# A change to a kernel

A Trainium2 kernel in raw Bass. Each change is traced through the code before it is run; then its result is given, and at the end why.

## The inputs

From the reference program:

~~~python
D_MODEL = 1024
BATCH = 1
SEQ = 512
DEPTH = 1
HEAD_DIM = 64
DSA_HEADS = 8
DIFF_HEADS = 4
DIFF_DIM = 64
IDX_HEADS = 8
IDX_DIM = 64
TOPK_MAX = 256
D_FF = 4 * D_MODEL
ROPE_THETA = 10000.0
EPS = 1e-6
Q_BLOCK = 128
NEG = -1e30
DSA_W = DSA_HEADS * HEAD_DIM
DIFF_W = DIFF_HEADS * 2 * DIFF_DIM
MIX_W = DSA_W + DIFF_W
IN_SIZES = (DSA_W, DSA_W, DSA_W,
            IDX_HEADS * IDX_DIM, IDX_DIM, IDX_HEADS,
            DIFF_W, DIFF_W, DIFF_W)
IN_COLS = int(sum(IN_SIZES))
SPLIT_POINTS = tuple(int(v) for v in np.cumsum(IN_SIZES)[:-1])
f32 = jnp.float32
N_HEADS_ATTN = 8
N_KV_HEADS = 2
HEAD_DIM_ATTN = 64
ATTN_GROUP = N_HEADS_ATTN // N_KV_HEADS
WINDOW = 128
ATTN_BLOCK = WINDOW
N_REL_BUCKETS = 32
REL_MAX_DISTANCE = 128
N_HEADS_MLSTM = 4
HEAD_DIM_MLSTM = 128
MLSTM_CHUNK = 64
CONV_WIDTH = 5
ATTN_Q_W = N_HEADS_ATTN * HEAD_DIM_ATTN
ATTN_KV_W = N_KV_HEADS * HEAD_DIM_ATTN
MLSTM_W = N_HEADS_MLSTM * HEAD_DIM_MLSTM
MLSTM_GATE_W = 2 * 2 * N_HEADS_MLSTM
def setup_inputs(seed=0):
    out = dict(first_inputs(seed))
    for name, value in second_inputs(seed + 1).items():
        if name != "x":
            out[name + "_2"] = value
    return out
def setup_inputs(seed=0):
    import zlib
    import numpy as np
    out = dict(_drawn_inputs(seed))
    spreads = {}
    factors = {'g_post_mix': 2.721,
     'g_pre_mlp': 2.857,
     'g_post_mlp': 2.903,
     'lambda_q1': 8.0,
     'norm1_g_2': 8.0,
     'attn_q_gain_2': 8.0,
     'attn_k_gain_2': 8.0,
     'attn_sink_2': 8.0,
     'rel_bias_table_2': 2.926,
     'mlstm_conv_b_2': 64.0,
     'mlstm_out_gain_2': 8.0,
     'merge_b_2': 8.0,
     'norm2_g_2': 4.714,
     'b_router_group_2': 5.27,
     'b_router_expert_2': 7.163}
    for name, (base, spread) in spreads.items():
        noise = np.random.default_rng([zlib.crc32(name.encode()), seed]).standard_normal(out[name].shape)
        drawn = base * np.exp(spread * noise) if base else spread * noise
        out[name] = __import__('jax').numpy.asarray(drawn.astype(out[name].dtype))
    for name, factor in factors.items():
        out[name] = (out[name] * factor).astype(out[name].dtype)
    return out
~~~

## The kernel

This version passes the check below. Parts that the changes do not touch are left out, as marked.

~~~python
import math
from contextlib import ExitStack
import numpy as np
import concourse.bass as bass
from concourse import mybir
F32 = mybir.dt.float32
I32 = mybir.dt.int32
ALU = mybir.AluOpType
ACT = mybir.ActivationFunctionType
AX = mybir.AxisListType
P = 128
D = 1024
SEQ = 512
NT = SEQ // P
KT = D // P
# ... lines 16 to 25 left out
CONV = 5
DM = 128
MROWS = 36
NE, NG, EPG = 32, 4, 8
# ... lines 30 to 36 stand in the diff
QA, KA, VA, QI, KI, WI, QD, KD, VD = 0, 512, 1024, 1536, 2048, 2112, 2120, 2632, 3144
QA2, KVA2, QM, KM, VM, OM, GM, MG = 0, 512, 768, 1280, 1792, 2304, 2816, 2832
def build(nc, io, out):
    ctx = ExitStack()
    with ctx:
        def sb(name, shape, dt=F32):
            return ctx.enter_context(nc.sbuf_tensor(name, shape, dt))
        def sem(name):
            return ctx.enter_context(nc.semaphore(name))
        ps = ctx.enter_context(nc.psum_tensor("ps", [P, 8, 512], F32))
        W = sb("W", [P, 6 * 4096])
        ring = [W[:, s * 4096:(s + 1) * 4096] for s in range(2)]
        R = W[:, 2 * 4096:]
        expert_w = [[W[:, (3 * s + j) * 4096:(3 * s + j + 1) * 4096] for j in range(3)] for s in (1, 0)]
        x = sb("x", [P, NT, D])
        hT = sb("hT", [P, KT, SEQ])
        mix = sb("mix", [P, NT, D])
        yT = sb("yT", [P, KT, SEQ])
        cbuf = sb("cbuf", [P, 8 * 516])
        stage = sb("stage", [P, 2, D])
        smb = sb("smb", [P, 4, 512])
        ptb = sb("ptb", [P, 2, 512])
        gb = sb("gb", [P, D])
        ident = sb("ident", [P, P])
# ... lines 61 to 64 left out
        gcol = sb("gcol", [P, 6, 8])
        small = sb("small", [P, 640])
        cur = [0]
        def col(n):
            a = cur[0]
            cur[0] += n
            assert cur[0] <= 640
# ... lines 72 to 112 left out
        selr = yT[0:MROWS, 6:8, :].rearrange("p a (r m) -> p (a r) m", m=P)
        onehot = smb[0:NE, 0, :]
# ... lines 115 to 120 stand in the diff
        gateb = sb("gateb", [P, 16])
        sink = sb("sink", [P, 8])
        gqk = sb("gqk", [P, 2])
        mergeb = sb("mergeb", [P, 16])
# ... lines 125 to 132 stand in the diff
        lg = cbuf[:, 0:NT * (NG + NE)].rearrange("p (i c) -> p i c", i=NT)
        msel = cbuf[:, 256:256 + 3 * NT * NE].rearrange("p (q i e) -> p q i e", q=3, i=NT)
# ... lines 135 to 142 left out
        iti = mix[:, 0, 0:P].bitcast(I32)
        rtw = ptb[:, :, :].rearrange("p a b -> p (a b)")
        rcur = [0]
        def work(*shape):
            n = int(np.prod(shape))
            a = rcur[0]
            rcur[0] += n
            assert rcur[0] <= 1024
            v = rtw[:, a:a + n]
            names = "abc"[:len(shape)]
            if len(shape) == 1:
                return v
            return v.rearrange(f"p ({' '.join(names)}) -> p {' '.join(names)}", **dict(zip(names, shape)))
        r_place = work(8)
        r_gm, r_low, r_v1, r_v2, r_dv, r_x2 = (work(NT) for _ in range(6))
        r_gd, r_ge, r_eq4, r_hg = (work(NT, NG) for _ in range(4))
        r_e, r_e2, r_eq8, r_h1, r_h2 = (work(NT, EPG) for _ in range(5))
        r_sel = work(NT, EPG, NG)
        r_off, r_rank, r_row = work(NE), work(NT, NE), work(NT, NE)
        r_ov, r_t, r_cum = work(NE), work(NE), work(NE)
        jw = smb[0:1, 3, :]
# ... lines 164 to 169 left out
        j_le = smb[0:1, 2, 0:MAXJOBS * NE].rearrange("p (j e) -> p j e", e=NE)
        xs = mix[:, 0:2, :]
        ys = mix[:, 2:4, :]
        xsT = yTw[:, 0:16 * BLK].rearrange("p (s k t) -> p s k t", s=2, k=KT)
        hTe = yTw[:, 16 * BLK:24 * BLK].rearrange("p (s k t) -> p s k t", s=2, k=4)
        sg = yTw[:, 24 * BLK:32 * BLK].rearrange("p (s k t) -> p s k t", s=2, k=4)
        yg = [hT[:, :, :].rearrange("p (a c) t -> p a (c t)", a=4), expert_w[0][0].rearrange("p (a c) -> p a c", a=4)]
# ... lines 177 to 179 left out
        w1, w2 = io["w_in"][0], io["w_in_2"][0]
# ... lines 181 to 185 left out
        chunks += [cols_of(io["w_out"][0], 512 * h, 512) for h in range(2)]
# ... lines 187 to 193 left out
        def ring_view(c, k, n):
            return ring[c % 2][:, 0:k * n].rearrange("p (k n) -> p k n", k=k)
        def gates_view(c):
            return ring[c % 2][:, KT * 256:KT * 272].rearrange("p (k n) -> p k n", k=KT)
        const_ready = sem("const_ready")
        zero_ready = sem("zero_ready")
# ... lines 200 to 206 stand in the diff
        dv = sem("dv")
        ac = sem("ac")
        sumsq_done, std_done = sem("sumsq_done"), sem("std_done")
        turn_src, turn_done, turn_evac = sem("turn_src"), sem("turn_done"), sem("turn_evac")
# ... lines 211 to 238 left out
        gate_done, gate_sig, u_done = sem("gate_done"), sem("gate_sig"), sem("u_done")
        logits_done, lg_ready, r_exp, r_exp_done = (
            sem("logits_done"), sem("lg_ready"), sem("r_exp"), sem("r_exp_done"))
# ... lines 242 to 248 stand in the diff
        wu_load = [sem(f"wu_load{s}") for s in range(2)]
        wd_load = [sem(f"wd_load{s}") for s in range(2)]
# ... lines 251 to 257 left out
        y_gather = [[sem(f"y_gather{c}_{i}") for i in range(NT)] for c in range(2)]
# ... lines 259 to 261 left out
        N_IDX_FROM = len(G1)
        for chunk, dst in ((2, qdT), (3, kdT)):
            G1 += [("rope", chunk, c, dst[:, c, :]) for c in range(4)]
        G1 += [("val", 4, i, vd[:, i, :]) for i in range(NT)]
        for chunk, dst in ((5, qaT), (6, kaT)):
            G1 += [("rope", chunk, c, dst[:, c, :]) for c in range(4)]
# ... lines 268 to 275 left out
        IDX = [(i, h) for i in range(1, NT) for h in range(8)]
        def idx_part(g):
            n = 3 * (g - N_IDX_FROM)
            return list(enumerate(IDX))[n:n + 3] if n >= 0 else []
        IDX_END = N_IDX_FROM + len(IDX) // 3
# ... lines 281 to 323 left out
        for half in range(2):
# ... lines 325 to 334 left out
        T_PRE, T_MIX, T_MLP, T_N1, T_BR, T_N2 = range(6)
# ... lines 336 to 338 left out
        def _(sp):
            for i in range(NT):
                sp.dma_start(x[:, i, :], io["x"][0, i * P:(i + 1) * P, :]).then_inc(x_load[i], 16)
            def load(c, src):
# ... lines 343 to 345 left out
                sp.dma_start(ring_view(c, k, n), src).then_inc(ring_load[c % 2], 16)
# ... lines 347 to 381 left out
            sp.wait_ge(turn_evac, 40)
# ... lines 383 to 389 left out
            for i in range(NT):
                sp.wait_ge(turn_src, 4 * NORM[T_N2] + i + 1)
# ... lines 392 to 412 left out
        def _(pool):
            step = [0]
            def then(ins):
                step[0] += 1
                ins.then_inc(zero_ready, 1)
                pool.wait_ge(zero_ready, step[0])
            for t, v in ((ident, 0.0), (cmask, 0.0), (fmask, 0.0), (ones, 0.0)):
                then(pool.memset(t[:, :], v))
            then(pool.affine_select(out=ident[:, :], in_=ident[:, :], compare_op=ALU.not_equal, fill=1.0,
                                    base=0, pattern=[[-1, P]], channel_multiplier=1))
            then(pool.affine_select(out=cmask[:, 384:512], in_=cmask[:, 384:512], compare_op=ALU.is_ge, fill=NEG,
                                    base=0, pattern=[[-1, P]], channel_multiplier=1))
            then(pool.affine_select(out=fmask[:, :], in_=fmask[:, :], compare_op=ALU.is_ge, fill=NEG,
                                    base=0, pattern=[[1, P]], channel_multiplier=-1))
            for r in range(2):
                then(pool.memset(ones[64 * r:64 * r + 64, 64 * r:64 * r + 64], 1.0))
            then(pool.iota(iti[:, :], pattern=[[1, P]], base=0, channel_multiplier=0))
            then(pool.tensor_copy(iot[:, :], iti[:, :]))
# ... lines 431 to 436 stand in the diff
                           cmask[0:BLK, 0:256].unsqueeze(1).broadcast_to([BLK, 4 * MAXJOBS, 256])).then_inc(y_zero, 16)
            pool.dma_start(gb[:, :], io["g_post_mlp"].partition_broadcast(P).rearrange("p o d -> p (o d)")).then_inc(gb_load, 16)
# ... lines 439 to 441 left out
            for dr in range(2):
                then(pool.affine_select(out=selr[:, 4 * dr:4 * dr + 4, :], in_=selr[:, 4 * dr:4 * dr + 4, :],
                                        compare_op=ALU.not_equal, fill=1.0, base=-32 * dr,
                                        pattern=[[-1, 4], [0, P]], channel_multiplier=1))
# ... lines 446 to 448 left out
            pool.wait_ge(bline_store, 16)
            skew = bass.AP(tensor=l_dram.tensor, offset=P - 1, ap=[[511, P], [P * 512, 8], [1, 3 * P]])
# ... lines 451 to 464 stand in the diff
                pool.wait_ge(h_store[s], 16 * (NT // 2))
            def fetch(e, s):
# ... lines 467 to 495 left out
        def _(pe):
            free_when = {}
            def take(*banks):
                for b in banks:
                    if b in free_when:
                        pe.wait_ge(*free_when.pop(b))
            pe.wait_ge(const_ready, 1)
            turns = [0]
            def turn(n, tiles=range(NT)):
                for i in tiles:
                    src = (mix if n in (T_MIX, T_BR) else None)
                    if n in NORM:
                        pe.wait_ge(turn_src, 4 * NORM[n] + i + 1)
                    elif n == T_MIX:
                        pe.wait_ge(o_evac, 2 * i + 2)
                    else:
                        pe.wait_ge(o_evac, 2 * NT + i + 1)
                        pe.wait_ge(mnorm_done, i + 1)
                    for half in range(2):
                        b = (2 * i + half) % 4
                        take(b)
                        for k in range(4):
                            f = (4 * half + k) * P
                            t = src[:, i, f:f + P] if src is not None else stage[:, i % 2, f:f + P]
                            ins = pe.transpose(ps[:, b, k * P:(k + 1) * P], t, ident[:, :])
                        ins.then_inc(turn_done, 1)
                        turns[0] += 1
                        free_when[b] = (turn_evac, turns[0])
# ... lines 524 to 526 left out
                if c != chunk_seen[0]:
                    pe.wait_ge(ring_load[c % 2], 16 * (c // 2 + 1))
                    chunk_seen[0] = c
# ... lines 530 to 535 stand in the diff
            for g, (kind, c, j, _) in enumerate(G1):
                bank = 4 + g % 4
                use_chunk(c)
                if kind in ("rope", "ki"):
                    ropes += 1
                    n = P if kind == "rope" else HD
                    group(bank, rope_done, ropes)
                    wv = ring_view(c, KT, 512 if kind == "rope" else 72)
                    for k in range(KT):
                        ins = pe.matmul(ps[0:n, bank, :], wv[:, k, j * P:j * P + n], hT[:, k, :],
                                        start=(k == 0), stop=(k == KT - 1))
                elif kind == "val":
                    vals += 1
                    group(bank, val_done, vals)
                    wv = ring_view(c, KT, 512)
                    for k in range(KT):
                        ins = pe.matmul(ps[:, bank, :], hT[:, k, j * P:(j + 1) * P], wv[:, k, :],
                                        start=(k == 0), stop=(k == KT - 1))
                else:
                    group(bank, wi_done, 1)
                    wv = ring_view(c, KT, 72)
                    for i in range(NT):
                        for k in range(KT):
                            ins = pe.matmul(ps[:, bank, 8 * i:8 * i + 8], hT[:, k, i * P:(i + 1) * P],
                                            wv[:, k, HD:72], start=(k == 0), stop=(k == KT - 1))
                ins.then_inc(proj_done, 1)
                if idx_part(g):
                    pe.wait_ge(rope_done, 5)
                    pe.wait_ge(ki_dup, 1)
                    for q, (i, h) in idx_part(g):
                        group(q % 4, relu_done, q + 1)
# ... lines 567 to 569 left out
            def attention(us):
                us = list(us)
                def scores(un):
                    for c, (q, k, _) in enumerate(un["maps"]):
                        m = un["m"] + c
                        group(m % 4, masked, m + 1)
                        pe.matmul(ps[:, m % 4, 0:un["w"]], q, k, start=True, stop=True).then_inc(score_done, 1)
                def turn_probs(un):
# ... lines 578 to 583 left out
                    group(4 + u % 2, pt_ready, u + 1)
                    for k in range(un["w"] // P):
                        ins = pe.transpose(ps[:, 4 + u % 2, k * P:(k + 1) * P], smb[:, m % 4, k * P:(k + 1) * P],
                                           ident[:, :])
                    ins.then_inc(probT_done, 1)
                def values(un):
# ... lines 590 to 592 left out
                    if un["h"] == 0:
                        group(bank, o_evac, un["g"] + 1)
# ... lines 595 to 610 left out
            turn(T_MIX)
            ydone = [0]
            def token_out(c0, nchunk, lhs, when, n):
                for half in range(2):
                    for q in range(nchunk):
                        c = c0 + half * nchunk + q
                        use_chunk(c)
                        for i in range(NT):
# ... lines 619 to 621 left out
                            for k in range(8):
                                ins = pe.matmul(ps[:, bank, :], lhs(8 * q + k, i), ring_view(c, KT, 512)[:, k, :],
                                                start=(q == 0 and k == 0), stop=(q == nchunk - 1 and k == 7))
                            if q == nchunk - 1:
                                ydone[0] += 1
                                ins.then_inc(y_done, 1)
                                free_when[bank] = when(i, half)
                                if half == 1 and i >= 2:
# ... lines 630 to 636 stand in the diff
            take(4, 5, 6, 7)
            with pe.Fori(0, 4) as it:
                for s in range(2):
                    pe.wait_ge(ring_load[s], it * 16 + 16 * ((C_UP + s) // 2 + 1))
                    for j in range(4):
                        f = 4 * s + j
                        pe.wait_ge(up_free, it * 8 + (f + 1))
                        for k in range(KT):
                            ins = pe.matmul(ps[:, 4 + f % 4, :], ring_view(s, KT, 512)[:, k, j * P:(j + 1) * P],
                                            hT[:, k, :], start=(k == 0), stop=(k == KT - 1))
# ... lines 647 to 649 left out
            pe.wait_ge(turn_evac, 32)
# ... lines 651 to 653 left out
            free_when[0] = (bline_ready, 1)
            count = dict(conv=0, vm=0, qn=0, om=0)
            pending = []
            def norm_sums():
# ... lines 658 to 661 left out
                group(b, hstd_done, q)
                pe.matmul(ps[:, b, :], ones[:, :], stage[:, 0, (q % 2) * 512:(q % 2) * 512 + 512],
                          start=True, stop=True).then_inc(ssb_done, 1)
            for g, (kind, c, j) in enumerate(G2):
# ... lines 666 to 668 left out
                if kind == "gates":
                    pe.wait_ge(gates_load, 16)
                    group(bank, gates_raw, 1)
                    for i in range(NT):
                        for k in range(KT):
                            ins = pe.matmul(ps[:, bank, 16 * i:16 * i + 16], hT[:, k, i * P:(i + 1) * P],
                                            gates_view(c)[:, k, :], start=(k == 0), stop=(k == KT - 1))
                elif kind in ("conv", "qnorm", "knorm", "om"):
                    if kind == "conv":
                        count["conv"] += 1
                        group(bank, conv_in, count["conv"])
                    elif kind == "om":
                        count["om"] += 1
                        group(bank, sig_done, count["om"])
# ... lines 683 to 707 left out
            for kind in range(2):
# ... lines 709 to 712 left out
                free_when[kind] = (grow_evac, kind + 1)
# ... lines 714 to 717 left out
            for kind in range(2):
                for i in range(NT):
                    n = kind * NT + i
                    ins = pe.transpose(ps[:, 2, n * MROWS:(n + 1) * MROWS], rows[0:MROWS, kind, i * P:(i + 1) * P],
                                       ident[0:MROWS, 0:MROWS])
# ... lines 723 to 727 left out
            def bcast_m(r):
                h, dr = r // 2, r % 2
                group(4 + r % 2, wexp_done, 7 * (r + 1))
                pe.matmul(ps[:, 4 + r % 2, :], selr[:, dr * 4 + h, :], rows[0:MROWS, 3, :],
                          start=True, stop=True).then_inc(mb_done, 1)
            def qk(h):
                for j in range(NT):
                    group(j, sw_done, 4 * (2 * h + 2))
# ... lines 736 to 738 left out
            def num(r):
                h, dr = r // 2, r % 2
                pe.wait_ge(sw_done, 4 * (r + 1))
                group(6, hsum_done, r + 1)
                group(7, hsum_done, r + 1)
# ... lines 744 to 756 left out
            for r in range(8):
                if r % 2 and r < 7:
                    qk(r // 2 + 1)
# ... lines 760 to 779 stand in the diff
                pe.wait_ge(branch_load, 16 * (half + 1))
                for j in range(4):
                    for br_ in range(2):
                        bank = (2 * bo + br_) % 4
                        group(bank, u_done, bo + 1)
                        for k in range(4):
                            ins = pe.matmul(ps[:, bank, :],
                                            ring[c % 2][:, br_ * 2048 + k * 512 + j * P:br_ * 2048 + k * 512 + (j + 1) * P],
                                            yT[:, 4 * br_ + k, :], start=(k == 0), stop=(k == 3))
                    bo += 1
                    ins.then_inc(y_done, 1)
                ydone[0] += 4
# ... lines 792 to 805 stand in the diff
                    pe.matmul(ps[:, 5, i * NE:(i + 1) * NE], ltri if j == i else allone, msel[:, 2, j, :],
                              start=(j == 0), stop=(j == i))
# ... lines 808 to 818 left out
            def turn_tokens(src, ready_sem):
                for k in range(KT):
                    ins = pe.transpose(ps[:, k // 4, (k % 4) * BLK:(k % 4 + 1) * BLK],
                                       src[:, k * P:(k + 1) * P], ident[0:BLK, 0:BLK])
                ins.then_inc(ready_sem, 1)
            wviews = [[expert_w[s][j].rearrange("p (k n) -> p k n", k=k) for j, k in enumerate((8, 8, 4))] for s in range(2)]
            def products(s, part, bank):
                for j in range(4):
                    for k in range(KT):
                        ins = pe.matmul(ps[:, bank, j * BLK:(j + 1) * BLK], wviews[s][part][:, k, j * P:(j + 1) * P],
                                        xsT[:, s, k, :], start=(k == 0), stop=(k == KT - 1))
# ... lines 830 to 881 left out
        def _(act):
            steps = [0]
            def then(ins):
                steps[0] += 1
                ins.then_inc(ac, 1)
                act.wait_ge(ac, steps[0])
            def bcast(src):
                return src.partition_broadcast(P)
            smalls = []
# ... lines 891 to 915 stand in the diff
            assert len(smalls) == N_SMALL, len(smalls)
            def sumsq(i, src, out_col, done, n_done):
                act.activation(ptb[:, :, :], src, ACT.Square, accum_out=out_col).then_inc(done, 1)
                act.wait_ge(done, n_done)
            def norm(n, i):
# ... lines 921 to 923 left out
                else:
                    act.wait_ge(x_ready, {T_MLP: 0, T_N1: 4, T_N2: 12}[n] + i + 1)
# ... lines 926 to 947 left out
            for g, (kind, _, _, dst) in enumerate(G1):
# ... lines 949 to 961 left out
                elif kind == "val":
                    act.wait_ge(proj_done, g + 1)
                    act.activation(dst, ps[:, bank, :], ACT.Copy).then_inc(val_done, 1)
# ... lines 965 to 971 left out
            def attention(us):
                us = list(us)
                def exps(un):
                    for c in range(len(un["maps"])):
# ... lines 976 to 980 left out
                        row = smb[:, m % 4, 0:un["w"]]
# ... lines 982 to 1012 left out
            with act.Fori(0, 4) as it:
                for f in range(8):
                    act.wait_ge(up_done, it * 8 + (f + 1))
                    act.activation(smb[:, f % 4, :], ps[:, 4 + f % 4, :], ACT.Relu).then_inc(up_relu, 1)
            act.wait_ge(up_free, FT + 4)
            act.dma_start(onehot, io["bucket_onehot"]).then_inc(onehot_load, 16)
            act.dma_start(wmask, io["window_mask"]).then_inc(onehot_load, 16)
            y_norm_then(1, T_N1)
            convs = vms = qn = oms = 0
            def silu(c):
                act.wait_ge(conv_done, c + 1)
                act.activation(qkT[:, c, :], qkT[:, c, :], ACT.Silu, bias=convb[:, c:c + 1]).then_inc(qk_ready, 1)
# ... lines 1025 to 1030 left out
            for g, (kind, _, c) in enumerate(G2):
                g += len(G1)
                bank = 4 + g % 4
                src = ps[:, bank, :]
# ... lines 1035 to 1043 left out
                if kind == "conv":
                    act.activation(convin[:, convs, 2:514], src, ACT.Copy).then_inc(conv_in, 1)
# ... lines 1046 to 1054 left out
                elif kind in ("qnorm", "knorm"):
# ... lines 1056 to 1058 left out
                    act.activation(stage[:, 0, (qn % 2) * 512:(qn % 2) * 512 + 512], src, ACT.Square).then_inc(sq_done, 1)
                    if qn >= 2:
                        head_std(qn - 1)
                elif kind == "va2":
                    act.activation(va2[:, :, :].rearrange("p i c -> p (i c)"), src, ACT.Copy).then_inc(va2_done, 1)
# ... lines 1064 to 1067 left out
                else:
                    act.activation(sigT[:, c, :], src, ACT.Sigmoid).then_inc(sig_done, 1)
# ... lines 1070 to 1089 left out
            for a in range(NT + 1):
                if a < NT:
                    if a >= 2:
                        act.wait_ge(mss_done, a - 1)
                    act.activation(stage[:, a % 2, 0:512], mix[:, a, 512:1024], ACT.Square).then_inc(msq_done, 1)
                if a >= 1:
                    act.wait_ge(mss_done, a)
                    at = 16 + 4 * (a - 1)
                    act.activation(hstd[:, at:at + 4], hss[:, at:at + 4], ACT.Sqrt, bias=epsc[:, 0:1], scale=1.0 / DM
                                   ).then_inc(mstd_done, 1)
            gs = 0
            for half in range(2):
                for br_ in range(2):
                    for j in range(4):
                        bank = 4 + gs % 4
                        gs += 1
                        act.wait_ge(proj_done, len(G1) + len(G2) + gs)
# ... lines 1107 to 1109 left out
                        act.activation(gates[:, br_, j, :], ps[:, bank, :], ACT.Sigmoid, bias=mergeb[:, b_:b_ + 1]
                                       ).then_inc(gate_sig, 1)
# ... lines 1112 to 1151 left out
        def _(dve):
            steps = [0]
            def then(ins):
                steps[0] += 1
                ins.then_inc(dv, 1)
                dve.wait_ge(dv, steps[0])
            def bc(col_, n):
                return col_.unsqueeze(len(col_.shape)).broadcast_to(list(col_.shape) + [n])
            turned = [0]
            def take_turned(n, i):
                for half in range(2):
# ... lines 1163 to 1165 left out
                    src = ps[:, (2 * i + half) % 4, :].rearrange("p (k t) -> p k t", k=4)
                    dst = (yT if n == T_BR else hT)[:, 4 * half:4 * half + 4, i * P:(i + 1) * P]
                    if n == T_N2 or (n == T_BR and half == 0):
                        dve.tensor_copy(dst, src).then_inc(turn_evac, 1)
                    elif n == T_BR:
                        then(dve.tensor_tensor(dst, src, bc(gcol[:, 4, 4:8], P), ALU.mult))
                        dve.tensor_tensor(dst, dst, sigT[:, :, i * P:(i + 1) * P], ALU.mult).then_inc(turn_evac, 1)
                    else:
                        gi = {T_PRE: 0, T_MIX: 1, T_MLP: 2, T_N1: 3}[n]
                        dve.tensor_tensor(dst, src, bc(gcol[:, gi, 4 * half:4 * half + 4], P), ALU.mult
                                          ).then_inc(turn_evac, 1)
            def norm_stage(n, i):
# ... lines 1178 to 1180 left out
                if i >= 2:
                    dve.wait_ge(turn_done, 8 * n + 2 * (i - 2) + 2)
                    if n == T_N2:
                        dve.wait_ge(h_store[i % 2], 16 * (i // 2))
                if n == T_N2:
# ... lines 1186 to 1196 left out
            def add_normed(e, n, i):
# ... lines 1198 to 1204 left out
                                              scalar=rsty[:, q:q + 1], in1=gb[:, :].rearrange("p (a b) -> p a b", a=2),
                                              op0=ALU.mult, op1=ALU.mult))
# ... lines 1207 to 1213 stand in the diff
            for n in range(2):
                then(dve.tensor_tensor_reduce(lam_in[:, 2 * n, :], lam_in[:, 2 * n, :], lam_in[:, 2 * n + 1, :],
# ... lines 1216 to 1220 left out
            def take_steps():
                for i in range(1, NT):
                    row = idx_s[:, i - 1, 0:(i + 1) * P]
                    for q in range(TOPK // 8):
                        then(dve.max(m8, row))
                        then(dve.match_replace(row, m8, row, TAKEN))
                        if q == TOPK // 8 - 1:
                            then(dve.tensor_scalar(dmask[:, i - 1, 0:(i + 1) * P], row, TAKEN, NEG,
# ... lines 1229 to 1232 left out
            for g, (kind, _, _, dst) in enumerate(G1):
                bank = 4 + g % 4
                if kind in ("rope", "ki"):
                    n = P if kind == "rope" else HD
                    d_ = dst if kind == "rope" else kiT[0:HD, :]
# ... lines 1238 to 1247 left out
                if idx_part(g):
                    dve.wait_ge(wi_done, 1)
                    for q, (i, h) in idx_part(g):
                        w = (i + 1) * P
                        dve.wait_ge(relu_done, q + 1)
                        row = idx_s[:, i - 1, 0:w]
                        if h == 0:
                            dve.tensor_scalar(row, rbuf[:, q % 2, 0:w], wi[:, i, h:h + 1], None, ALU.mult
                                              ).then_inc(comb_done, 1)
                        else:
                            dve.wait_ge(comb_done, q)
                            dve.scalar_tensor_tensor(out=row, in0=rbuf[:, q % 2, 0:w], scalar=wi[:, i, h:h + 1],
                                                     in1=row, op0=ALU.mult, op1=ALU.add).then_inc(comb_done, 1)
                        if h == 7:
                            dve.wait_ge(comb_done, q + 1)
                            then(dve.tensor_scalar(row, row, IDX_SCALE, None, ALU.mult))
# ... lines 1264 to 1271 stand in the diff
            def attention(us):
                us = list(us)
                def scores(un):
                    w = un["w"]
                    for c, (_, _, mask) in enumerate(un["maps"]):
# ... lines 1277 to 1280 left out
                        dve.tensor_tensor_reduce(smb[:, m % 4, 0:w], ps[:, m % 4, 0:w], mask, 1.0, LOWEST,
# ... lines 1282 to 1289 left out
                def difference(un):
# ... lines 1291 to 1294 left out
                    a_, b_ = smb[:, m % 4, 0:un["w"]], smb[:, (m + 1) % 4, 0:un["w"]]
# ... lines 1296 to 1298 left out
                def outputs(un):
# ... lines 1300 to 1306 left out
                    dve.tensor_tensor(mix[:, i, 0:512].rearrange("p (h e) -> p h e", h=8),
# ... lines 1308 to 1344 left out
            with dve.Fori(0, 4) as it:
                for f in range(8):
                    dve.wait_ge(up_relu, it * 8 + (f + 1))
                    dve.tensor_tensor(uT[:, bass.ds(it * 8 + f, 1), :], smb[:, f % 4:f % 4 + 1, :],
                                      smb[:, f % 4:f % 4 + 1, :], ALU.mult).then_inc(up_free, 1)
# ... lines 1350 to 1448 left out
            def head_sum(r):
# ... lines 1450 to 1457 left out
                at = slice(512 + h * DM, 512 + (h + 1) * DM)
                for b_ in range(2):
                    dst = mix[:, 2 * b_:2 * b_ + 2, at]
# ... lines 1461 to 1479 left out
            for a in range(NT + 1):
                if a < NT:
                    dve.wait_ge(msq_done, a + 1)
                    at = 16 + 4 * a
                    dve.tensor_reduce(hss[:, at:at + 4], stage[:, a % 2, 0:512].rearrange("p (h e) -> p h e", h=4),
                                      AX.X, ALU.add).then_inc(mss_done, 1)
                if a >= 1:
                    i = a - 1
                    at = 16 + 4 * i
# ... lines 1489 to 1491 left out
                    dve.tensor_tensor(mv, mv, bc(hrs[:, at:at + 4], DM), ALU.mult).then_inc(mnorm_done, 1)
# ... lines 1493 to 1495 left out
            for half in range(2):
                for j in range(4):
                    bo = 4 * half + j
                    dve.wait_ge(y_done, 16 + bo + 1)
                    dve.wait_ge(gate_sig, 8 * half + 4 + j + 1)
# ... lines 1501 to 1504 left out
            def add_half(half, i):
                dve.wait_ge(y_done, 24 + 4 * half + i + 1)
                at = x[:, i, half * 512:(half + 1) * 512]
                dve.tensor_tensor(at, at, ps[:, 2 * i + half, :], ALU.add).then_inc(x_ready, 1)
# ... lines 1509 to 1511 left out
            for a in range(NT + 2):
                if a < NT:
                    add_half(1, a)
                if 0 <= a - 1 < NT:
                    norm_stage(T_N2, a - 1)
                if 0 <= a - 2:
                    take_turned(T_N2, a - 2)
            dve.wait_ge(logits_done, 1)
            nall = NG + NE
            then(dve.tensor_tensor(lg[:, :, :], ps[:, 4, 0:NT * nall].rearrange("p (i c) -> p i c", i=NT),
                                   br[:, :].unsqueeze(1).broadcast_to([P, NT, nall]), ALU.add))
            gl = lg[:, :, 0:NG]
            el = lg[:, :, NG:nall].rearrange("p i (g e) -> p i e g", g=NG)
# ... lines 1525 to 1532 left out
            first_best(gl, NG, r_gm, r_eq4, r_low, r_hg)
            dve.tensor_tensor(r_gd, gl, bc(r_gm, NG), ALU.subtract).then_inc(r_exp, 1)
            then(dve.tensor_tensor(r_sel, el, r_hg.unsqueeze(2).broadcast_to([P, NT, EPG, NG]), ALU.mult))
# ... lines 1536 to 1541 left out
            for c, hot in enumerate((r_h1, r_h2)):
                ins = dve.tensor_tensor(msel[:, c, :, :].rearrange("p i (g e) -> p i g e", g=NG),
                                        r_hg.unsqueeze(3).broadcast_to([P, NT, NG, EPG]),
                                        hot.unsqueeze(2).broadcast_to([P, NT, NG, EPG]), ALU.mult)
# ... lines 1546 to 1548 left out
            then(dve.tensor_reduce(r_gm, r_ge, AX.X, ALU.add))
            then(dve.reciprocal(r_gm, r_gm))
            then(dve.tensor_scalar(r_low, r_x2, 1.0, None, ALU.add))
# ... lines 1552 to 1557 stand in the diff
            for k in range(2, NBLK):
                then(dve.tensor_scalar(r_t, cnt, float(k * BLK), None, ALU.is_gt))
# ... lines 1560 to 1567 left out
            then(dve.tensor_scalar(over, ranks, float(BLK), None, ALU.is_ge))
# ... lines 1569 to 1577 left out
            then(dve.tensor_tensor(from_block, bc(rows8, BLOCKS), block_tok[:, 0:1, :].broadcast_to(all_blocks), ALU.is_ge))
# ... lines 1579 to 1581 left out
            for c in range(2):
                at = block_tok[:, NT * c:NT * (c + 1), :]
                dve.tensor_tensor(at, at, bc(tokid[:, :], BLOCKS), ALU.mult)
# ... lines 1585 to 1650 left out
def kernel(**inputs):
# ... lines 1652 to 1654 left out
    arrays, io = {}, {}
    given = {name: np.ascontiguousarray(inputs[name]) for name in _INS}
    for name, a in {**given, **shape_constants()}.items():
        arrays[f"in_{name}"] = a
        io[name] = nc.dram_tensor(f"in_{name}", a.shape, mybir.dt.from_np(a.dtype), kind="ExternalInput").ap()
# ... lines 1660 to 1663 left out
~~~

## The check

Each version is built for the chip and then run in the instruction-level simulator with its race detector on. The run must end, and the outputs must be finite and agree with the reference within bounds. A version can fail by a data race, a semaphore race, a deadlock, NaN or inf, wrong values, a read of memory that it has not written, or a refusal by the build. The simulator fills memory that was never written with NaN and refuses most reads of bytes that still belong to an earlier tile.

## Change 1, to the kernel above

~~~diff
--- before.py
+++ after.py
@@ -30,7 +30,7 @@
 DE = 512
 BLK = 96
 NBLK = -(-SEQ // BLK)
-N_SMALL = 26
+N_SMALL = 15
 MAXJOBS = 2 * SEQ // BLK
 BLOCKS = NE + MAXJOBS
 ROWS = BLOCKS * BLK
@@ -115,6 +115,11 @@
         wmask = smb[0:8, 1, :]
         bline = smb[0:8, 2, :]
         colsb = gw[3].rearrange("p (q i r) -> p q i r", q=2, i=NT)
+        VECS = (("g_pre_mix", "(k p) -> k p"), ("g_pre_mlp", "(k p) -> k p"), ("norm1_g_2", "(k p) -> k p"),
+                ("mlstm_out_gain_2", "h p -> h p"), ("g_diff_sub", "(k p) -> k p"), ("mlstm_conv_b_2", "(k p) -> k p"),
+                ("merge_b_2", "(k p) -> k p"), ("mlstm_conv_w_2", "w (k p) -> (w k) p"))
+        N_VECS = 3 * KT + 4 + 1 + 8 + 16 + 8 * CONV
+        vec_rows = mix[0:N_VECS, 1, 0:P]
         mden = sb("mden", [P, 4, 4])
         convw = sb("convw", [P, 8, CONV])
         convb = sb("convb", [P, 8])
@@ -125,8 +130,7 @@
         btab = sb("btab", [NE, 8])
         yTw = yT[:, :, :].rearrange("p a b -> p (a b)")
         late = 32 * BLK
-        wr = yTw[:, late:late + KT * (NG + NE)].rearrange("p (k e) -> p k e", k=KT)
-        late += KT * (NG + NE)
+        wr = smb[:, 0, 0:KT * (NG + NE)].rearrange("p (k e) -> p k e", k=KT)
         ltri = yTw[:, late:late + P]
         allone = yTw[:, late + P:late + 2 * P]
         br = sb("br", [P, NG + NE])
@@ -200,7 +204,7 @@
         x_load = [sem(f"x_load{i}") for i in range(NT)]
         small_load = sem("small_load")
         gb_load = sem("gb_load")
-        gain_load = sem("gain_load")
+        gain_load, vecs_done, vecs_taken = sem("gain_load"), sem("vecs_done"), sem("vecs_taken")
         ring_load = [sem(f"ring_load{s}") for s in range(2)]
         branch_load, gates_load = sem("branch_load"), sem("gates_load")
         down_used = sem("down_used")
@@ -242,7 +246,7 @@
         h_store = [sem(f"h_store{s}") for s in range(2)]
         sel_ready, rank_done, slots_ready, y_zero = (
             sem("sel_ready"), sem("rank_done"), sem("slots_ready"), sem("y_zero"))
-        wr_load = sem("wr_load")
+        wr_load, masks_ready = sem("wr_load"), sem("masks_ready")
         fetches = sem("fetches")
         idT_done, ids_ready, job_ready = sem("idT_done"), sem("ids_ready"), sem("job_ready")
         wg_load = [sem(f"wg_load{s}") for s in range(2)]
@@ -431,6 +435,7 @@
             then(pool.iota(iti[:, 0:NT], pattern=[[P, NT]], base=0, channel_multiplier=1))
             then(pool.tensor_copy(tokid[:, :], iti[:, 0:NT]))
             pool.memset(gcol[:, 1, 0:4], 1.0).then_inc(const_ready, 1)
+            pool.wait_ge(turn_evac, 8)
             pool.dma_start(gb[:, :], io["g_post_mix"].partition_broadcast(P).rearrange("p o d -> p (o d)")).then_inc(gb_load, 16)
             pool.wait_ge(x_ready, 4)
             pool.dma_start(y_dram[NE * BLK:ROWS, :].rearrange("(s j) (q c) -> s (j q) c", s=BLK, c=256),
@@ -451,14 +456,14 @@
             pool.dma_start(bias, skew).then_inc(bias_load, 16)
             pool.wait_ge(hsum_done, 8)
             pool.dma_start(gb[:, :], io["norm2_g_2"].partition_broadcast(P).rearrange("p o d -> p (o d)")).then_inc(gb_load, 16)
+            for dst, name in ((wr[:, :, 0:NG], "w_router_group_2"), (wr[:, :, NG:NG + NE], "w_router_expert_2")):
+                pool.dma_start(dst, io[name][0].rearrange("(k p) e -> p k e", p=P), allow_slow_non_contiguous=True
+                               ).then_inc(wr_load, 16)
             pool.wait_ge(u_done, 8)
             then(pool.memset(allone, 1.0))
             then(pool.memset(ltri, 0.0))
-            then(pool.affine_select(out=ltri, in_=ltri, compare_op=ALU.is_ge, fill=1.0,
-                                    base=0, pattern=[[-1, P]], channel_multiplier=1))
-            for dst, name in ((wr[:, :, 0:NG], "w_router_group_2"), (wr[:, :, NG:NG + NE], "w_router_expert_2")):
-                pool.dma_start(dst, io[name][0].rearrange("(k p) e -> p k e", p=P), allow_slow_non_contiguous=True
-                               ).then_inc(wr_load, 16)
+            pool.affine_select(out=ltri, in_=ltri, compare_op=ALU.is_ge, fill=1.0,
+                               base=0, pattern=[[-1, P]], channel_multiplier=1).then_inc(masks_ready, 1)
             pool.wait_ge(y_zero, 16)
             pool.wait_ge(ids_ready, 1)
             for s in range(2):
@@ -530,6 +535,9 @@
             def group(bank, wait, value):
                 take(bank)
                 free_when[bank] = (wait, value)
+            pe.wait_ge(gain_load, 16 * len(VECS))
+            pe.transpose(ps[:, 7, 0:N_VECS], vec_rows, ident[0:N_VECS, 0:N_VECS]).then_inc(vecs_done, 1)
+            free_when[7] = (vecs_taken, 1)
             turn(T_PRE)
             pe.wait_ge(turn_evac, 8)
             ropes = vals = 0
@@ -630,7 +638,9 @@
                                     turn(n, [i - 2])
                             elif i == NT - 1:
                                 ins.then_inc(down_used, 1)
-                turn(n, [2, 3])
+                turn(n, [2])
+                if n != T_N2:
+                    turn(n, [3])
             pe.wait_ge(turn_evac, 16)
             token_out(C_WO, 1, lambda k, i: hT[:, k, i * P:(i + 1) * P], lambda i, half: (x_ready, i + 1), T_MLP)
             pe.wait_ge(turn_evac, 24)
@@ -760,20 +770,22 @@
                 num(r)
                 if r + 2 < 8:
                     bcast_m(r + 2)
-            turn(T_BR)
-            gs = bo = 0
-            for half in range(2):
+            def merge_gates(half):
                 for br_ in range(2):
                     c = C_MERGE + 3 * half + br_
                     use_chunk(c)
                     for j in range(4):
-                        bank = 4 + gs % 4
-                        gs += 1
-                        group(bank, gate_sig, gs)
+                        gs = 8 * half + 4 * br_ + j
+                        group(4 + gs % 4, gate_sig, gs + 1)
                         for k in range(KT):
-                            ins = pe.matmul(ps[:, bank, :], ring_view(c, KT, 512)[:, k, j * P:(j + 1) * P], hT[:, k, :],
-                                            start=(k == 0), stop=(k == KT - 1))
+                            ins = pe.matmul(ps[:, 4 + gs % 4, :], ring_view(c, KT, 512)[:, k, j * P:(j + 1) * P],
+                                            hT[:, k, :], start=(k == 0), stop=(k == KT - 1))
                         ins.then_inc(proj_done, 1)
+            bo = 0
+            for half in range(2):
+                merge_gates(half)
+                if half == 0:
+                    turn(T_BR)
                 c = C_MERGE + 3 * half + 2
                 pe.wait_ge(turn_evac, 40)
                 use_chunk(c)
@@ -792,14 +804,17 @@
             pe.wait_ge(u_done, 8)
             token_out(C_WO2, 1, lambda k, i: merged[:, k, i * P:(i + 1) * P],
                       lambda i, half: (x_ready, 8 + 4 * half + i + 1), T_N2)
-            pe.wait_ge(turn_evac, 48)
             pe.wait_ge(wr_load, 32)
             take(4, 5, 6, 7)
             for i in range(NT):
+                if i == 2:
+                    turn(T_N2, [3])
+                pe.wait_ge(turn_evac, 40 + 2 * (i + 1))
                 for k in range(KT):
                     ins = pe.matmul(ps[:, 4, i * (NG + NE):(i + 1) * (NG + NE)], hT[:, k, i * P:(i + 1) * P],
                                     wr[:, k, :], start=(k == 0), stop=(k == KT - 1))
             ins.then_inc(logits_done, 1)
+            pe.wait_ge(masks_ready, 1)
             pe.wait_ge(sel_ready, 1)
             for i in range(NT):
                 for j in range(i + 1):
@@ -891,25 +906,21 @@
             def small_in(dst, src):
                 smalls.append(dst)
                 act.dma_start(dst, src, allow_slow_non_contiguous=True).then_inc(small_load, 16)
-            act.dma_start(gcol[:, 0, :], io["g_pre_mix"][0].rearrange("(k p) -> p k", p=P), allow_slow_non_contiguous=True
-                          ).then_inc(gain_load, 16)
-            for n, name in ((2, "g_pre_mlp"), (3, "norm1_g_2")):
-                small_in(gcol[:, n, :], io[name][0].rearrange("(k p) -> p k", p=P))
-            small_in(gcol[:, 4, 4:8], io["mlstm_out_gain_2"][0].rearrange("h p -> p h"))
-            small_in(gcol[:, 5, 0:1], io["g_diff_sub"][0].rearrange("(k p) -> p k", p=P))
+            row = 0
+            for name, pattern in VECS:
+                src = io[name][0].rearrange(pattern, p=P)
+                act.dma_start(vec_rows[row:row + src.shape[0], :], src).then_inc(gain_load, 16)
+                row += src.shape[0]
+            assert row == N_VECS
             for n, name in enumerate(("lambda_q1", "lambda_k1", "lambda_q2", "lambda_k2")):
                 small_in(lam_in[:, n, :], bcast(io[name][0]))
             small_in(rope[:, 0, :], io["rope_cos"])
             small_in(rope[:, 1, :], io["rope_sin"])
-            for w in range(CONV):
-                small_in(convw[:, :, w], io["mlstm_conv_w_2"][0, w].rearrange("(k p) -> p k", p=P))
-            small_in(convb[:, :], io["mlstm_conv_b_2"][0].rearrange("(k p) -> p k", p=P))
             small_in(gateb[:, :], bcast(io["mlstm_gate_b_2"][0].rearrange("a b c -> (a b c)")))
             small_in(sink[:, :], bcast(io["attn_sink_2"][0]))
             for h in range(2):
                 small_in(gqk[64 * h:64 * h + 64, 0:1], io["attn_q_gain_2"][0].rearrange("(p o) -> p o", o=1))
                 small_in(gqk[64 * h:64 * h + 64, 1:2], io["attn_k_gain_2"][0].rearrange("(p o) -> p o", o=1))
-            small_in(mergeb[:, :], io["merge_b_2"][0].rearrange("(k p) -> p k", p=P))
             small_in(btab[:, :], io["rel_bias_table_2"])
             small_in(br[:, 0:NG], bcast(io["b_router_group_2"][0]))
             small_in(br[:, NG:NG + NE], bcast(io["b_router_expert_2"][0]))
@@ -1207,7 +1218,13 @@
                 dve.tensor_tensor(x[:, i, :], x[:, i, :], st, ALU.add).then_inc(x_ready, 1)
             dve.wait_ge(const_ready, 1)
             then(dve.memset(epsc[:, :], EPS))
-            dve.wait_ge(gain_load, 16)
+            dve.wait_ge(vecs_done, 1)
+            for dst, at, n in ((gcol[:, 0, :], 0, 8), (gcol[:, 2, :], 8, 8), (gcol[:, 3, :], 16, 8), (gcol[:, 4, 4:8], 24, 4),
+                               (gcol[:, 5, 0:1], 28, 1), (convb[:, :], 29, 8), (mergeb[:, :], 37, 16)):
+                dve.tensor_copy(dst, ps[:, 7, at:at + n])
+            dve.tensor_copy(convw[:, :, :], ps[:, 7, 53:53 + 8 * CONV].rearrange("p (w k) -> p k w", w=CONV)
+                            ).then_inc(vecs_taken, 1)
+            dve.wait_ge(vecs_taken, 1)
             norm(T_PRE)
             dve.wait_ge(small_load, 16 * N_SMALL)
             then(dve.tensor_scalar(gcol[:, 1, 4:8], gcol[:, 5, 0:1].broadcast_to([P, 4]), 1.0 - LAM_INIT, None, ALU.mult))
@@ -1264,8 +1281,8 @@
                             diag = idx_s[:, i - 1, w - P:w]
                             then(dve.scalar_tensor_tensor(out=diag, in0=cmask[:, 384:512], scalar=LOWEST / NEG,
                                                           in1=diag, op0=ALU.mult, op1=ALU.add))
-                if g >= IDX_END:
-                    for _ in range(3):
+                if g >= N_IDX_FROM + 3:
+                    for _ in range(3 if g >= IDX_END else 2):
                         next(steps_left, None)
             for _ in steps_left:
                 pass
@@ -1552,6 +1569,7 @@
             then(dve.reciprocal(r_low, r_low))
             then(dve.tensor_tensor(wpos[:, 0, :], r_low, r_gm, ALU.mult))
             then(dve.tensor_tensor(wpos[:, 1, :], wpos[:, 0, :], r_x2, ALU.mult))
+            dve.wait_ge(masks_ready, 1)
             dve.wait_ge(rank_done, 1)
             cnt = ps[:, 5, NT * NE:(NT + 1) * NE]
             then(dve.tensor_scalar(r_ov, cnt, float(BLK), None, ALU.is_gt))
~~~

### Trace

1. Hunks in order.
- `N_SMALL` 26 → 15.
- `VECS`, `N_VECS`, `vec_rows = mix[0:N_VECS, 1, 0:P]`.
- `wr` moves from `yTw` to `smb[:, 0, 0:288]`; `ltri`/`allone` move down.
- New semaphores `vecs_done`, `vecs_taken`, `masks_ready`.
- Pool: wait `turn_evac` 8 before the first `gb` load; `wr` loads move ahead of `u_done`; the last mask op increments `masks_ready`.
- PE: transpose of `vec_rows` into bank 7.
- PE: for `T_N2`, tile 3's turn moves into the logits loop.
- PE: `merge_gates(0)` runs before `turn(T_BR)`.
- PE: router waits become per tile, plus `masks_ready`.
- Act: eight row DMAs replace the column loads.
- DVE: copies from bank 7.
- DVE: top-k steps start earlier.
- DVE: a `masks_ready` wait.

2. Counts. Remaining `small_in` calls: 4 lambdas, 2 rope, gateb, sink, 4 `gqk`, btab, 2 `br` = 15, equal to `N_SMALL`. Rows: 8+8+8+4+1+8+16+40 = 93; `N_VECS` = 24+4+1+8+16+40 = 93, under 128 partitions. The conv pattern `"w (k p) -> (w k) p"` merges steps 1024 and 128 into 40 rows with step 128.

3. Column map. The starts on DVE are 0, 8, 16, 24, 28, 29, 37, 53, the prefix sums of the rows. The conv columns are in order (w k), and `"p (w k) -> p k w"` yields [P,8,5], matching `convw`. The destinations are those of the removed loads.

4. Is `vec_rows` complete before the transpose? Eight DMAs of 16 give 128, and PE waits `16 * len(VECS)` = 128, the full total; no intermediate value is used, as the Trainium skill requires of DMA semaphores. `ident` is covered by PE's `const_ready` wait. `iti` is `mix[:, 0, 0:P]`, disjoint from slot 1. The printed writers of `mix` slot 1 come in attention, after DVE has passed `vecs_done`.

5. Bank 7. The transpose is fp32, input [93,128], identity 93×93, output 128×93: 372 bytes of one bank. `turn(T_PRE)` uses banks 0–3. The first G1 use of bank 7 passes `take`, which finds `(vecs_taken, 1)`. So PE cannot write while DVE reads. The eight DVE copies have disjoint outputs; the last carries the increment and DVE waits on it. The Trainium skill gives VectorE a strict FIFO queue, so the last completion covers the earlier copies before `take_turned` reads `gcol`.

6. Readers on Act: `convb` is read after `conv_done`, which follows on DVE; `mergeb` is read after `proj_done`, and PE has passed `vecs_taken` by then. `gcol[:, 1, 0:4]`, Pool's bytes, are untouched by the copies. Closed.

7. Does Pool's `turn_evac` 8 close a cycle? T_PRE needs `x_load`, the gains and `const_ready`; `const_ready` is incremented on the line above the wait. The printed T_PRE evacuation uses `gcol`, not `gb`. No cycle.

8. `wr` in `smb`. 8×36 = 288 of 512 columns. Writers wait `hsum_done` 8, after the last head sum, so attention, the relu tiles and `onehot` are long consumed. Later printed users of `smb` are `j_le` (slot 2) and `jw` (slot 3). DVE's merge body (left out after the `gate_sig` wait) is not visible; the printed code shows no write to slot 0 before the logits. PE waits `wr_load` 32, both loads in full.

9. Masks. `late` stays 3072, so `allone` and `ltri` cover 3072–3327 of `yTw`, inside `yT[:, 6]`. PE's last reads of `yT` precede `u_done` 8, and Pool waits that. `sg` ends at 3072. The two memsets keep `then`; the select increments `masks_ready`, PE waits 1 before the rank matmuls, and no printed Pool instruction reads the mask afterwards. DVE also waits on it, and Pool's path needs only `u_done`, issued earlier by DVE. No cycle.

10. T_N2 by hand. In `token_out`, half 1 turns tile 0 at i=2 and tile 1 at i=3, then tile 2. Bank 2i+half sends i=2,3 to banks 4–7; `take(4,5,6,7)` waits up to `x_ready` 16. Logits i=0 waits 42, i=1 waits 44. At i=2, `turn(T_N2, [3])` needs `turn_src` for tile 3 and banks 2,3 freed by tile 1's evacuation (44). DVE at a=4 stages tile 3, needing only tile 1 turned, then evacuates tile 2 → 46. At a=5 it evacuates tile 3 → 48, which i=3 awaits. Turn order is still 0,1,2,3. No cycle; `hT` columns differ between tiles. Bank 4 holds each column group start to stop uninterrupted, since the transposes go to banks 2,3. `ins` at the end is the last logits matmul.

11. `merge_gates`. gs = 8·half+4·br_+j gives 0–7, then 8–15, the old numbering, and the same chunk order. For gs 0–3 the banks wait on `wexp_done` and `hsum_done` 8, both already due; gs 4–7 wait `gate_sig` 1–4. Act reaches the sigmoids after its `msq`/`mss` loop, which needs only DVE, not T_BR. So T_BR follows without a cycle there. The branch matmuls still wait `turn_evac` 40.

12. Could SP starve this? `sp.wait_ge(turn_evac, 40)` would block if chunks C_MERGE or C_MERGE+1 were loaded only after it. The loads around it are left out; what follows shortly is the T_N2 stage, which suggests a guard on later weights. Likewise the address of `gates` is not printed: if it shared `mix`, Act could now write before T_BR reads. Neither is shown.

13. Early top-k. At offset k = g − N_IDX_FROM, q runs 3k…3k+2. Row i=1 ends at q=7 (k=2), row 2 at q=15 (k=5), row 3 at q=23 (k=7). Steps start at k=3, after row 1 is scaled and masked under `then`. Two steps for k=3–7 make 10; the yields are left out, but at one round per step even 8 rounds per row reach row 2 only at k=7, after k=5. Row 3 comes later than IDX_END. Closed on that reading.

14. No printed line shows a fault. The riskiest new access is the `wr` load into `smb[:, 0]`, closed by `pool.wait_ge(hsum_done, 8)`; the remaining doubt is the unseen SP order and the location of `gates`. The forecast is a pass.

Verdict before the run: it passes the check (chance of passing: 80 in 100).

### Result

The version passed the check.

## Why change 1 passed

A near version failed with a data race:

~~~text
RaceCondition: Single-core race (core 0)
READ(yT) without proper synchronization with prior op WRITE(yT) which is Pool instruction #35, but this READ is only synchronized with Pool instructions through #27.
Prior Instruction I-326 :  PL TensorScalarAffineSelect out=[dt.float32@yT_set+3072:[[4096, 128], [1, 128]]] in=[R[Pool_val_1065353216_327], dt.float32@yT_set+3072:[[4096, 128], [1, 128]]] base=0 pattern=[[-1, 128]] channel_multiplier=1 compare_op=AluOpType.is_ge fill_value=nan  update:S[zero_ready]++1
[cut]
~~~

From that version to this one:

~~~diff
--- before.py
+++ after.py
@@ -247,5 +247,5 @@
         sel_ready, rank_done, slots_ready, y_zero = (
             sem("sel_ready"), sem("rank_done"), sem("slots_ready"), sem("y_zero"))
-        wr_load = sem("wr_load")
+        wr_load, masks_ready = sem("wr_load"), sem("masks_ready")
         fetches = sem("fetches")
         idT_done, ids_ready, job_ready = sem("idT_done"), sem("ids_ready"), sem("job_ready")
@@ -463,6 +463,6 @@
             then(pool.memset(allone, 1.0))
             then(pool.memset(ltri, 0.0))
-            then(pool.affine_select(out=ltri, in_=ltri, compare_op=ALU.is_ge, fill=1.0,
-                                    base=0, pattern=[[-1, P]], channel_multiplier=1))
+            pool.affine_select(out=ltri, in_=ltri, compare_op=ALU.is_ge, fill=1.0,
+                               base=0, pattern=[[-1, P]], channel_multiplier=1).then_inc(masks_ready, 1)
             pool.wait_ge(y_zero, 16)
             pool.wait_ge(ids_ready, 1)
@@ -815,4 +815,5 @@
                                     wr[:, k, :], start=(k == 0), stop=(k == KT - 1))
             ins.then_inc(logits_done, 1)
+            pe.wait_ge(masks_ready, 1)
             pe.wait_ge(sel_ready, 1)
             for i in range(NT):
@@ -1569,4 +1570,5 @@
             then(dve.tensor_tensor(wpos[:, 0, :], r_low, r_gm, ALU.mult))
             then(dve.tensor_tensor(wpos[:, 1, :], wpos[:, 0, :], r_x2, ALU.mult))
+            dve.wait_ge(masks_ready, 1)
             dve.wait_ge(rank_done, 1)
             cnt = ps[:, 5, NT * NE:(NT + 1) * NE]
~~~

The place most easily broken is the mask `ltri`, written by Pool and read by PE's rank matmuls. In the kernel before the change, Pool issued the two `wr` DMAs after `then(pool.affine_select(out=ltri, ...))`, which waits for its own completion. PE's `pe.wait_ge(wr_load, 32)` therefore covered the masks as well. The change moves the `wr` loads ahead of `pool.wait_ge(u_done, 8)`, so `wr_load` says nothing about the masks any more.

The near version kept `then(...)` there, which raises only `zero_ready`, and no printed PE line waits on that. Its message names this write: a Pool `TensorScalarAffineSelect` at `yT_set+3072`, which is `32 * BLK` with `BLK` 96, updating `zero_ready`. The reader is not named; it is likely the PE matmul with `ltri if j == i else allone`.

This version increments `masks_ready` on the select itself, and PE waits for it before those matmuls. The earlier `then` waits on the two memsets put `allone` behind the same increment. The rule, from the message: a read must be synchronised with the write it follows; a semaphore covers only what precedes its increment. DVE waits for `masks_ready` too; whether that wait is needed was not run.

On a chip. No chip run of this version is shown, and a pass in the simulator leaves that open.

The trace in hindsight. One clause is too strong: step 10 says that staging tile 3 needs "only tile 1 turned", but the printed `dve.wait_ge(h_store[i % 2], 16 * (i // 2))` makes it wait for an `h_store` count as well; the pass shows that this closes no cycle. Step 9 decided it: the select increments `masks_ready` and PE waits 1 before the rank matmuls, with `late` at 3072, which agrees with the message's offset. It did not state that `wr_load` had covered the masks before. Step 14 named the `wr` load as the riskiest access, while the near run shows the mask hand-over failing. Steps 8, 12 and 13 rested on left-out lines: DVE's merge body, SP's loads and the address of `gates`, and the yields in `take_steps`. The pass settles in the simulator that SP's order does not deadlock and that those accesses do not race there.

To carry over. When a DMA is moved earlier past other writes on its issuing engine, list every consumer that used the DMA's semaphore as proof of those writes too, and check that each now waits on an increment made after them.
